# A change to a kernel

A Trainium2 kernel in raw Bass. Each change is traced through the code before it is run; then its result is given, and at the end why.

## The inputs

From the reference program:

~~~python
D_MODEL = 1024
BATCH = 1
SEQ = 256
DEPTH = 1
D_MIX = D_MODEL
D_A = D_MIX // 2
D_B = D_MIX - D_A
A_GROUPS = 8
A_GROUP_DIM = D_A // A_GROUPS
CHUNK = 128
B_HEADS = 8
HEAD_DIM = D_B // B_HEADS
DILATED_BRANCHES = ((128, 1), (512, 4), (2048, 16))
ROPE_THETA = 10000.0
D_IN = 2 * D_A + 3 * D_B
N_KEYS = 128
N_EXPERTS = N_KEYS * N_KEYS
PEER_HEADS = 8
PEER_TOPK = 16
D_KEY = 256
PEER_TOKEN_BLOCK = 128
EPS = 1e-6
DEPTH_2 = 2
CHUNK_2 = 64
QBLOCK = 128
HEAD_DIM_2 = 64
HEADS_A = 8
HEADS_B = 8
WIDTH_A = HEADS_A * HEAD_DIM_2
WIDTH_B = HEADS_B * HEAD_DIM_2
D_MIX_2 = WIDTH_A + WIDTH_B
IDX_HEADS = 8
IDX_DIM = 64
TOPK_MAX = 256
N_BUCKETS = 32
MAX_DISTANCE = 128
ALPHA = (2.0 * DEPTH_2) ** 0.25
DN_BETA = (8.0 * DEPTH_2) ** -0.25
LN_EPS = 1e-5
SPLIT_SIZES = (WIDTH_A, WIDTH_A, WIDTH_A, WIDTH_A,
               WIDTH_B, WIDTH_B, WIDTH_B, WIDTH_B,
               IDX_HEADS * IDX_DIM, IDX_DIM, IDX_HEADS)
N_IN = int(sum(SPLIT_SIZES))
def setup_inputs(seed=0):
    out = dict(first_inputs(seed))
    for name, value in second_inputs(seed + 1).items():
        if name != "x":
            out[name + "_2"] = value
    return out
def setup_inputs(seed=0):
    import zlib
    import numpy as np
    out = dict(_drawn_inputs(seed))
    spreads = {}
    factors = {'ln_v_g': 3.63,
     'ln_v_b': 3.498,
     'b_spatial': 3.227,
     'out_norm_a_g': 3.397,
     'out_norm_b_g': 3.49,
     'norm2_g': 3.085,
     'final_norm_g': 2.819,
     'rel_bias_2': 6.848}
    for name, (base, spread) in spreads.items():
        noise = np.random.default_rng([zlib.crc32(name.encode()), seed]).standard_normal(out[name].shape)
        drawn = base * np.exp(spread * noise) if base else spread * noise
        out[name] = __import__('jax').numpy.asarray(drawn.astype(out[name].dtype))
    for name, factor in factors.items():
        out[name] = (out[name] * factor).astype(out[name].dtype)
    return out
~~~

## The kernel

This version passes the check below. Parts that the changes do not touch are left out, as marked.

~~~python
import math
from contextlib import ExitStack
import numpy as np
import concourse.bass as bass
from concourse import mybir
F32 = mybir.dt.float32
F32R = mybir.dt.float32r
F16 = mybir.dt.float16
U32 = mybir.dt.uint32
ALU = mybir.AluOpType
ACT = mybir.ActivationFunctionType
AX = mybir.AxisListType
P = 128
T = 256
NB = T // P
D = 1024
# ... lines 17 to 19 left out
NK = 128
TOPK = 16
LAYERS = 2
EPS = 1e-6
# ... lines 24 to 28 left out
SLOTS = 3
UNIT = 1024
TD = 224
# ... lines 32 to 39 stand in the diff
DOWN_TURNS = 20
GATE_PARTS = 2
GATE_SCALE = 2.0 ** 14
# ... lines 43 to 49 left out
def constants():
# ... lines 51 to 56 left out
    rows = lambda a: a.reshape(NB, P, -1).transpose(1, 0, 2).reshape(P, -1)
# ... lines 58 to 62 left out
    parts["iota"] = np.tile(np.arange(P), (P, 1))
# ... lines 64 to 83 left out
    return where, np.concatenate([np.asarray(a, np.float32) for a in parts.values()], 1)
EARLY = 2 * NB * HD + NB * T + SPAN
U_IN = 0
U_OUT = U_IN + 20
U_QUERY = U_OUT + 8
U_PEER1 = U_QUERY + 16
U_AMID = U_PEER1 + U_AHEAD
U_DOWN = U_PEER1 + NK
U_LAYER = U_DOWN + NK
UNITS_PER_LAYER = 9 * 4 + 1 + 8
U_KI = [U_LAYER + layer * UNITS_PER_LAYER + 4 for layer in range(LAYERS)]
TURN_AT = 6 * DOWN_TURNS + 2
# ... lines 96 to 107 stand in the diff
def first_plan():
    before = {3: [("relative", 0)], 10: [("turned", 0)], 11: [("scores", 0)], 13: [("scores", 1), ("exps", 0)],
              15: [("probs", 0), ("exps", 1)], 16: [("values", 0), ("moments_v", 0)],
# ... lines 111 to 122 left out
LAYER_GROUPS = ["qI", "kI", "qA", "kA", "qB", "kB", "vB", "vA", "gA", "gB"]
def layer_plan():
    before = {6: [("turn_w", 0)], 7: [("index", 0), ("top", 0)], 9: [("index", 1)], 10: [("bias", 0)],
              14: [("stick_z", 0)], 15: [("stick_z", 1)], 16: [("top", 1), ("stick_exp", 0)], 17: [("stick_exp", 1)],
              18: [("stick_ln", 0)], 19: [("stick_ln", 1)],
              20: [("stick_sp", 0), ("stick_sp", 1)], 21: [("tail", 0)], 22: [("tail", 1)],
              23: [("tail_exp", 0), ("scores", 0)], 24: [("tail_exp", 1)], 25: [("exps", 0)],
              27: [("probs", 0), ("bias", 1)], 28: [("values", 0)], 29: [("scores", 1)],
# ... lines 131 to 138 left out
def amid_after(quad):
    if quad == QUADS - 1:
        return AMID - 1
    j = quad - FIRST_AMID
    return j if 0 <= j < AMID - 1 else None
def finished_before(quad):
# ... lines 145 to 162 stand in the diff
    if g < G_QUERY:
        return U_OUT + 4 * (g - G_OUT + 1)
    if g < G_LAYER:
        return U_QUERY + 4 * (g - G_QUERY + 1)
    layer, j = divmod(g - G_LAYER, G_PER_LAYER)
# ... lines 168 to 174 stand in the diff
        sb = lambda name, shape, dt=F32: ctx.enter_context(nc.sbuf_tensor(name, shape, dt))
        psum = lambda name, shape: ctx.enter_context(nc.psum_tensor(name, shape, F32))
        sem = lambda name: ctx.enter_context(nc.semaphore(name))
# ... lines 178 to 181 left out
        flat = sb("H", [P, NK * T])
        H = flat[:, 0:NK * TD].rearrange("p (a t) -> p a t", t=TD)
# ... lines 184 to 189 left out
        ident, iota, suffix, ones = const("ident"), const("iota"), const("suffix"), const("ones")
# ... lines 191 to 194 left out
        X = sb("X", [P, NB, D])
# ... lines 196 to 199 left out
        RB = sb("RB", [P, T])
# ... lines 201 to 204 left out
        ring = sb("ring", [P, SLOTS, UNIT])
        ringh = sb("ringh", [P, SLOTS, UNIT], F32R)
        ringl = sb("ringl", [P, SLOTS, UNIT], F32R)
        stat = sb("stat", [P, NB, 16])
# ... lines 209 to 220 left out
        GP = sb("GP", [P, GATE_PARTS, T], F16)
        ln_eps = sb("ln_eps", [P, 1])
        at = [0]
        def place(n):
            v = flat[:, at[0]:at[0] + n]
            at[0] += n
            assert at[0] <= NK * T
            return v
        XN = place(2048).rearrange("p (b d) -> p b d", b=NB)
# ... lines 230 to 258 left out
        IXF = place(512).rearrange("p (b n k) -> p b n k", b=NB, n=2 * NH)
        SC = place(256).rearrange("p (b h k) -> p b h k", b=NB, h=NH)
        CI = place(256).bitcast(U32).rearrange("p (b h k) -> p b h k", b=NB, h=NH)
        CH = IX.rearrange("p b (a h) k -> p a b h k", a=2)
        PICK = place(768).rearrange("p (a b n) -> p a b n", a=3, b=NB)
        CWK = QT.rearrange("p n t -> p (n t)").rearrange("p (b h k) -> p b h k", b=NB, h=NH)
# ... lines 265 to 276 stand in the diff
        KW, KD = place(256), PICKT[:, 2, :]
        TM = [place(1024).rearrange("p (b d) -> p b d", b=NB) for _ in range(4)]
        VAT, GAT, VBT, GBT = TM
        Z = place(3072).rearrange("p (h q) -> p h q", h=NH)
        SP_ = place(3072).rearrange("p (h q) -> p h q", h=NH)
        EA = place(3072).rearrange("p (h q) -> p h q", h=NH)
# ... lines 283 to 290 left out
        W4 = psum("W4", [P, 4, 512])
# ... lines 292 to 297 left out
        A8 = A4[:, :, :].rearrange("p b (c t) -> p (b c) t", c=2)
# ... lines 299 to 301 left out
        slot_in = [sem(f"slot_in{n}") for n in range(SLOTS)]
        unit_used = sem("unit_used")
# ... lines 304 to 316 left out
        gmax_ready, gexp_done, pick_ready, pickT_done, pickT_ready = (sem(n) for n in (
            "gmax_ready", "gexp_done", "pick_ready", "pickT_done", "pickT_ready"))
        u_gelu = sem("u_gelu")
        hot_ready, gate_done, gate_act, gate_dve = sem("hot_ready"), sem("gate_done"), sem("gate_act"), sem("gate_dve")
# ... lines 321 to 328 stand in the diff
        r_ready, rb_done, rb_ready, x_back = sem("r_ready"), sem("rb_done"), sem("rb_ready"), sem("x_back")
        end_turned, end_kept = sem("end_turned"), sem("end_kept")
# ... lines 331 to 339 left out
        hi_done, lo_done, tr_lo = sem("hi_done"), sem("lo_done"), sem("tr_lo")
# ... lines 341 to 348 left out
        def _(sp):
            unit = [0]
            def load(src):
                u = unit[0]
                if u >= SLOTS:
                    sp.wait_ge(lo_done, u - SLOTS + 1)
                sp.dma_start(ring[:, u % SLOTS, :], src).then_inc(slot_in[u % SLOTS], 16)
# ... lines 356 to 394 left out
            for tb in range(NB):
                for half in range(2):
                    c = slice(half * 512, (half + 1) * 512)
                    sp.wait_ge(layer_x, 2 * NB * (LAYERS - 1) + 2 * tb + half + 1)
                    sp.dma_start(out[0, tb * P:(tb + 1) * P, c], X[:, tb, c]).then_inc(x_done, 16)
            sp.wait_ge(x_done, 16 * 2 * NB)
        @block.gpsimd
        def _(pool):
            pool.memset(zeros[:], 0.0).then_inc(zero_ready, 1)
            pool.memset(ln_eps[:], LN_EPS).then_inc(eps_set, 1)
            pool.dma_start(gain[:, 0:3, :].rearrange("p a c -> p (a c)"), cols).then_inc(small_in[1], 16)
            pool.dma_start(w_idx[:, :, :, :].rearrange("p l c n -> p (l c n)"), w2_wi).then_inc(late_in, 16)
            pool.dma_start(relb[0:BUCKETS, :], rel_bias).then_inc(late_in, 16)
            def split_low(u):
                slot = u % SLOTS
                pool.wait_ge(hi_done, u + 1)
                pool.tensor_tensor(ringl[:, slot, :], ring[:, slot, :], ringh[:, slot, :].bitcast(F32), ALU.subtract)\
                    .then_inc(lo_done, 1)
            for u in range(U_PEER1):
                split_low(u)
                if u == 0:
                    pool.dma_start(cst_early, consts[:, 0:EARLY]).then_inc(small_in[0], 16)
                if u == SLOTS - 1:
                    pool.dma_start(LV, rows[:, 0:1024]).then_inc(small_in[2], 16)
                    pool.dma_start(bias_s[:], bsT).then_inc(small_in[3], 16)
                if u == 2 * SLOTS:
                    pool.dma_start(WST.rearrange("p g q -> p (g q)"), wsT).then_inc(wst_in, 16)
                    pool.dma_start(keysT.rearrange("p a k -> p (a k)"), skT).then_inc(wst_in, 16)
# ... lines 423 to 433 stand in the diff
                if u == 4 * SLOTS:
# ... lines 435 to 473 stand in the diff
            pool.dma_start(LNW, lng2[0]).then_inc(ln_in, 16)
            pool.wait_ge(lo_done, U_LAYER + SLOTS - 1)
            split_low(U_LAYER + SLOTS - 1)
            pool.wait_ge(skew_out, 16)
            pool.dma_start(BT, bass.AP(skewed.tensor, T - P - 1, [[TABLE, P], [SPAN, NH], [1, 3 * P]])).then_inc(bias_in, 16)
# ... lines 479 to 487 left out
        def _(pe):
            unit = [0]
            grp = [0]
            def used(ins):
                ins.then_inc(unit_used, 1)
# ... lines 493 to 705 left out
            def ahead(i, s):
                pe.wait_ge(lo_done, SLOTS * i + (U_PEER1 + s + 1))
                pe.wait_ge(u_gelu, SLOTS * i + (s + 1))
                up((U_PEER1 + s) % SLOTS, s)
# ... lines 710 to 722 left out
            for q in range(QUADS):
# ... lines 724 to 735 left out
                if j is not None:
                    if j == 0:
                        pe.wait_ge(u_gelu, SLOTS + U_AHEAD)
                    pe.wait_ge(lo_done, U_AMID + j + 1)
# ... lines 740 to 742 left out
            pe.wait_ge(lo_done, U_DOWN + 1)
            pe.wait_ge(hl_done, 1)
            down(U_DOWN % SLOTS, 0, first=True)
            pe.wait_ge(lo_done, U_DOWN + 2)
            pe.wait_ge(hl_done, 2)
            down((U_DOWN + 1) % SLOTS, 1)
            with pe.Fori(0, DOWN_TURNS) as i:
                for n in range(2, 8):
                    pe.wait_ge(lo_done, 6 * i + (U_DOWN + n + 1))
                    pe.wait_ge(hl_done, 6 * i + (n + 1))
                    down((U_DOWN + n) % SLOTS, n % 2)
            for n in range(6 * DOWN_TURNS + 2, NK):
                pe.wait_ge(lo_done, U_DOWN + n + 1)
                pe.wait_ge(hl_done, n + 1)
                down((U_DOWN + n) % SLOTS, n % 2, final=n == NK - 1)
                if n == TURN_AT:
                    pe.wait_ge(x_in, 32)
                    for c in range(KC):
                        for tb in range(NB):
# ... lines 762 to 768 stand in the diff
            unit[0] = U_LAYER
            grp[0] = G_LAYER
# ... lines 771 to 935 left out
        def _(act):
            steps = [0]
            squares = [0]
            def step(ins):
                ins.then_inc(act_step, 1)
                steps[0] += 1
                act.wait_ge(act_step, steps[0])
            def rms(tb, src, junk, width, slot):
                step(act.activation(junk, src, ACT.Square, accum_out=stat[:, tb, slot:slot + 1]))
                step(act.activation(stat[:, tb, slot + 1:slot + 2], stat[:, tb, slot:slot + 1], ACT.Copy,
                                    scale=1.0 / width, bias=EPS))
# ... lines 947 to 964 left out
            def transposed_high(n, g, chunks=range(KC), seen=0):
                for at, c in enumerate(chunks, seen):
                    act.wait_ge(tr_done, KC // 2 * n + at // 2 + 1)
                    scale = 1.0 if g is None else gain[:, g, c:c + 1]
# ... lines 969 to 980 left out
            for step_name, arg in first_plan():
# ... lines 982 to 1001 left out
                elif step_name == "exps":
                    act.wait_ge(att_max, arg + 1)
                    for h in range(NH):
                        sm = (SM, SM1)[arg][:, h, :]
                        last = act.activation(sm, sm, ACT.Exp, bias=nmax[:, arg, h:h + 1],
                                              accum_out=lsum[:, arg, h:h + 1])
# ... lines 1008 to 1031 left out
            for tb in range(NB):
# ... lines 1033 to 1036 left out
                act.activation(stat[:, tb, 7:8], stat[:, tb, 0:1], ACT.Copy, scale=1.0 / D, bias=EPS).then_inc(half_sq, 1)
# ... lines 1038 to 1041 left out
                act.activation(stat[:, tb, 2:3], stat[:, tb, 1:2], ACT.Sqrt).then_inc(sqrt_done, 1)
            split_high(U_QUERY + SLOTS)
            act.wait_ge(kept, NB)
            act.dma_start(x_kept.rearrange("(b p) d -> p b d", p=P), X[:]).then_inc(x_saved, 16)
# ... lines 1046 to 1051 left out
            split_high(U_PEER1 + SLOTS)
            for tb in range(NB):
                act.wait_ge(keys_done, tb + 1)
                act.activation(SS[:, tb, 0:8, :].rearrange("p n k -> p (n k)"),
# ... lines 1056 to 1082 stand in the diff
            act.wait_ge(end_turned, 1)
            act.activation(gain[:, 3, :], A8[:, 4, 0:KC], ACT.Copy).then_inc(end_kept, 1)
            act.wait_ge(rest_in, 16)
            act.wait_ge(pickT_ready, 1)
            act.activation(IOTA, iota, ACT.Copy).then_inc(iota_set, 1)
            def last_hots(quad):
# ... lines 1089 to 1092 left out
                act.wait_ge(hot_abs, (4 - HOTS_BY_VECTOR) * (quad + 1))
                hot = FIRST_HOT[:, quad % 2, HOTS_BY_VECTOR:4, :]
                act.activation(hot, hot, ACT.Relu, scale=-1.0, bias=1.0).then_inc(hot_act, 1)
            def copy_gates(quad):
                c = U_AHEAD + finished_before(quad)
                act.wait_ge(gate_dve, quad + 3)
                act.activation(H[:, c:NK, 4 * quad:4 * quad + 4],
                               W4[:, quad % 2, :].rearrange("p (t e) -> p e t", t=4)[:, c:NK, :],
                               ACT.Copy, scale=1.0 / GATE_SCALE).then_inc(gate_act, 1)
            act.nop().then_inc(gate_act, 2)
            act.wait_ge(x_saved, 16)
            def column_high(col, part):
                act.wait_ge(h_final, col + 1)
                act.activation(HP[:, part, TD:2 * TD], H[:, bass.ds(col, 1), :].rearrange("p a t -> p (a t)"), ACT.Copy)\
                    .then_inc(hh_done, 1)
            def next_high(unit, slot_count, slot):
# ... lines 1109 to 1130 stand in the diff
                j = amid_after(q)
                if j is not None:
                    gated = gated_before(j)
                    act.wait_ge(unit_used, U_AMID + j + 1)
                    if j >= 2:
                        act.wait_ge(col_done, j - 1)
# ... lines 1137 to 1146 stand in the diff
                    u = U_DOWN + n + SLOTS
                    act.wait_ge(unit_used, 6 * i + (U_DOWN + n + 1))
                    column_high(6 * i + (n + 2), n % 2)
                    next_high(6 * i + (U_DOWN + n + 1), 32 * i + 16 * (u // SLOTS + 1), u % SLOTS)
            step(act.activation(primer[:, 0:1], zeros[:, 0:1], ACT.Sqrt))
            for n in range(6 * DOWN_TURNS, NK - 1):
                u = U_DOWN + n + SLOTS
                act.wait_ge(unit_used, U_DOWN + n + 1)
                if n == TURN_AT:
                    act.wait_ge(hl_done, -(-KC * T // TD))
# ... lines 1157 to 1162 left out
            for p in range(KC // 2 + 1):
                if p < KC // 2 - 1:
                    act.wait_ge(pair_done, p + 1)
                elif p == KC // 2 - 1:
                    act.wait_ge(unit_used, U_LAYER)
                for c in FIRST_CHUNKS[2 * p:2 * p + 2]:
                    act.activation(XTF[:, c, 0:TD], DOWN[c][:, 0:TD], ACT.Copy).then_inc(xt_kept, 1)
# ... lines 1170 to 1179 left out
            for layer in range(LAYERS):
# ... lines 1181 to 1185 left out
                for step_name, arg in layer_plan():
# ... lines 1187 to 1194 left out
                    elif step_name == "out":
# ... lines 1196 to 1209 left out
                        else:
                            for tb in range(NB):
                                scale = 1.0 if layer else stat[:, tb, 3:4]
# ... lines 1213 to 1232 left out
                    elif step_name == "exps":
                        keys = P * (arg + 1)
                        act.wait_ge(att_max, r + 1)
                        for h in range(NH):
                            last = act.activation(SM[:, h, 0:keys], SM[:, h, 0:keys], ACT.Exp, bias=nmax[:, 0, h:h + 1],
                                                  accum_out=lsum[:, 0, h:h + 1])
# ... lines 1239 to 1249 left out
                for tb in range(NB):
                    split_high(U_LAYER + UNITS_PER_LAYER * (layer + 1) + more * 2 * tb)
                    act.wait_ge(mean_out, NB * layer + tb + 1)
                    step(act.activation(MIX[:, tb, :], X[:, tb, :], ACT.Square, bias=stat[:, tb, 10:11],
                                        accum_out=stat[:, tb, 4:5]))
# ... lines 1255 to 1258 left out
        def _(dve):
            steps = [0]
            roots = [0]
            def step(ins):
                ins.then_inc(dve_step, 1)
                steps[0] += 1
                dve.wait_ge(dve_step, steps[0])
# ... lines 1266 to 1270 left out
            def transposed_low(n, g, chunks=range(KC)):
                for at, c in enumerate(chunks):
                    dve.wait_ge(tr_act, high_seen[0] + 2 * (at // 2) + 2)
                    scale = 1.0 if g is None else gain[:, g, c:c + 1]
# ... lines 1275 to 1290 left out
            for step_name, arg in first_plan():
                if step_name == "out" and FIRST_GROUPS[arg] in "qk":
                    dve.wait_ge(small_in[0], 16)
                    dve.wait_ge(unit_used, units_through(arg))
                    for tb in range(NB):
                        src = A4[:, 2 * (arg % 2) + tb, :].rearrange("p (h e c) -> p h e c", h=NH, e=2)
# ... lines 1297 to 1375 left out
            for tb in range(NB):
                for half in range(2):
                    g = G_OUT + half
                    if tb:
                        dve.wait_ge(unit_used, U_OUT + OUT_ORDER.index((half, 1)) + 1)
# ... lines 1381 to 1386 left out
                dve.scalar_tensor_tensor(out=stat[:, tb, 1:2], in0=stat[:, tb, 4:5], scalar=1.0 / D, in1=stat[:, tb, 7:8],
                                         op0=ALU.mult, op1=ALU.add).then_inc(mean_in, 1)
                if tb:
                    dve.wait_ge(grp_free[G_OUT % 2], 2 * (G_OUT // 2 + 1))
                    dve.wait_ge(grp_free[(G_OUT + 1) % 2], 2 * ((G_OUT + 1) // 2 + 1))
                    dve.nop().then_inc(kept, NB)
# ... lines 1393 to 1401 stand in the diff
                dve.tensor_copy(QT[:, 4 * n + 2:4 * n + 4, :], A8[:, 4 * (g % 2) + 2:4 * (g % 2) + 4, :])\
                    .then_inc(grp_free[g % 2], 1)
            for tb in range(NB):
# ... lines 1405 to 1411 stand in the diff
                for k in range(n):
                    last = dve.max(values(k)[:, 0:8], src(k))
                step(last)
                for k in range(n):
                    dve.max_index(indices(k)[:, 0:8], values(k)[:, 0:8], src(k))
                for k in range(n):
                    last = dve.match_replace(work(k), values(k)[:, 0:8], src(k), -GONE)
                step(last)
                for k in range(n):
                    last = dve.max(values(k)[:, 8:16], work(k))
                step(last)
# ... lines 1423 to 1429 stand in the diff
                pairs = V16[:, tb, :, :].rearrange("p (h a) k -> p h a k", a=2)
                step(dve.tensor_copy(SECOND, pairs[:, :, 1, :]))
                step(dve.tensor_tensor(CAND[:, tb, :, :].rearrange("p h (i j) -> p h i j", i=TOPK),
                                       pairs[:, :, 0, :].unsqueeze(3).broadcast_to([P, NH, TOPK, TOPK]),
                                       SECOND.unsqueeze(2).broadcast_to([P, NH, TOPK, TOPK]), ALU.add))
                top16(lambda n: SC[:, tb, n, :], lambda n: CI[:, tb, n, :], lambda n: CAND[:, tb, n, :],
                      lambda n: CWK[:, tb, n, :], NH)
                dve.tensor_tensor(PICK[:, 2, tb, :].rearrange("p (h k) -> p h k", h=NH), SC[:, tb, :, :],
                                  SC[:, tb, :, 0:1].broadcast_to([P, NH, TOPK]), ALU.subtract).then_inc(gmax_ready, 1)
# ... lines 1439 to 1442 left out
                for a in range(2):
                    step(dve.tensor_tensor(EQ, CF[:, a, tb, :, :].unsqueeze(3).broadcast_to([P, NH, TOPK, TOPK]),
                                           iota[:, 0:TOPK].unsqueeze(1).unsqueeze(1).broadcast_to([P, NH, TOPK, TOPK]),
# ... lines 1446 to 1487 stand in the diff
                first, s = 4 * quad, quad % 2
                for n in range(4):
                    tt = slice(first + n, first + n + 1)
                    dve.scalar_tensor_tensor(out=GATED_HOT[:, s, n, :, :],
                                             in0=IOTA.unsqueeze(1).broadcast_to([P, GATE_PARTS, P]), scalar=PICKT[:, 1, tt],
# ... lines 1493 to 1498 left out
            def apply_gates(quad):
                c = U_AHEAD + finished_before(quad)
                if c > U_AHEAD:
                    dve.wait_ge(col_done, c - U_AHEAD)
                h = H[:, 0:c, 4 * quad:4 * quad + 4]
                dve.scalar_tensor_tensor(out=h, in0=W4[:, quad % 2, :].rearrange("p (t e) -> p e t", t=4)[:, 0:c, :],
                                         scalar=1.0 / GATE_SCALE, in1=h, op0=ALU.mult, op1=ALU.mult).then_inc(gate_dve, 1)
            def finish_amid(j):
                col, gated = U_AHEAD + j, gated_before(j)
# ... lines 1508 to 1517 left out
            dve.wait_ge(u_gelu, SLOTS + U_AHEAD)
            for q in range(QUADS):
                dve.wait_ge(gate_done, q + 1)
                apply_gates(q)
                if q + 2 < QUADS:
# ... lines 1523 to 1534 stand in the diff
                    .then_inc(lo_done, 1)
            def column_low(col, part):
                dve.wait_ge(hh_done, col + 1)
                dve.tensor_tensor(HP[:, part, 0:TD], H[:, col, :], HP[:, part, TD:2 * TD].bitcast(F32), ALU.subtract)\
# ... lines 1539 to 1547 stand in the diff
                        .then_inc(gath_used, 1)
            dve.wait_ge(gate_dve, 2 + QUADS)
            dve.wait_ge(col_done, AMID - 1)
            dve.nop().then_inc(h_final, NK - 1)
# ... lines 1552 to 1556 left out
            dve.wait_ge(lo_done, U_DOWN + SLOTS)
# ... lines 1558 to 1591 left out
            for layer in range(LAYERS):
# ... lines 1593 to 1596 left out
                for step_name, arg in layer_plan():
# ... lines 1598 to 1629 left out
                    elif step_name == "top":
                        sco = SCO[:, :, 0:keys]
                        for k in range(N_PICK):
                            src, dst = sco[:, (k + 1) % 2, :], sco[:, k % 2, :]
# ... lines 1634 to 1689 left out
                    elif step_name in ("gate_a", "gate_b"):
                        if step_name == "gate_a":
                            dve.wait_ge(stick_out, NB * (layer + 1))
                            g, gate, c = g0 + LAYER_GROUPS.index("gA"), GAT, slice(0, 512)
                        else:
                            dve.wait_ge(att_out, NB * (layer + 2))
                            g, gate, c = g0 + LAYER_GROUPS.index("gB"), GBT, slice(512, 1024)
# ... lines 1697 to 1704 left out
                def add_half(tb, half):
                    g = g0 + 10 + half
                    c = slice(half * 512, (half + 1) * 512)
                    dve.scalar_tensor_tensor(out=X[:, tb, c], in0=X[:, tb, c], scalar=ALPHA,
                                             in1=A4[:, 2 * (g % 2) + tb, :], op0=ALU.mult, op1=ALU.add,
                                             accum_out=stat[:, tb, 8 + half:9 + half]).then_inc(grp_free[g % 2], 1)
                for tb in range(NB):
                    add_half(tb, 0)
                for tb in range(NB):
# ... lines 1714 to 1728 left out
                    for half in range(2):
                        c = slice(half * 512, (half + 1) * 512)
                        dve.scalar_tensor_tensor(out=X[:, tb, c], in0=XN[:, tb, c], scalar=stat[:, tb, 6:7], in1=LNB[:, c],
                                                 op0=ALU.mult, op1=ALU.add).then_inc(layer_x, 1)
def _groups(w, n):
    return w.reshape(4, 2, P, n, 512).transpose(3, 0, 2, 1, 4).reshape(n, 4, P, UNIT)
def kernel(**inputs):
# ... lines 1736 to 1741 left out
    w2 = a["w_in_2"]
    starts = [4096, 0, 512, 2048, 2560, 3072, 1024, 1536, 3584]
    host = {
        "x": a["x"],
# ... lines 1746 to 1753 stand in the diff
        "w_in": _groups(a["w_in"][0], 5),
# ... lines 1755 to 1761 stand in the diff
                            for w in w2]),
        "w2_wi": _np.stack([w[:, 4672:4680].reshape(KC, P, NH).transpose(1, 0, 2) for w in w2], 1).reshape(P, -1),
        "w_out2": _np.stack([_groups(w, 2) for w in a["w_out_2"]]),
        "lng2": _np.broadcast_to(_np.concatenate([a["ln_g_2"], a["ln_b_2"]], 1)[:, None, :], (LAYERS, P, 2 * D)),
# ... lines 1766 to 1779 left out
~~~

## The check

Each version is built for the chip and then run in the instruction-level simulator with its race detector on. The run must end, and the outputs must be finite and agree with the reference within bounds. A version can fail by a data race, a semaphore race, a deadlock, NaN or inf, wrong values, a read of memory that it has not written, or a refusal by the build. The simulator fills memory that was never written with NaN and refuses most reads of bytes that still belong to an earlier tile.

## Change 1, to the kernel above

~~~diff
--- before.py
+++ after.py
@@ -32,8 +32,9 @@
 TS = T - TD
 HP_END = 2 * TD + TS
 U_AHEAD = 75
-BEFORE_PICKS = 39
-LOWS_BY_POOL = 42
+BEFORE_PICKS = 45
+LOWS_BEFORE_PICKS = 60
+STAGE = 15
 QUADS = TD // 4
 AMID = NK - U_AHEAD
 FIRST_AMID = 1
@@ -96,12 +97,10 @@
 FOLD_AT = TURN_AT + 2
 FIRST_CHUNKS = [4, 5, 6, 7, 0, 1, 2, 3]
 FIRST_COLUMN = [7, 6, 0, 1, 3, 5, 2, 4]
-PICK_ORDER = (1, 0)
 GROUPS = P // TS
 GATHERS = NK // GROUPS
 GATHER_SLOTS = 3
-DOTS_AT_ONCE = 3
-DOTS_AHEAD = DOTS_AT_ONCE + (U_AHEAD - LOWS_BY_POOL) // 2
+FIRST_ADDED = 26
 G_OUT, G_QUERY, G_LAYER, G_PER_LAYER = 5, 7, 11, 12
 FIRST_GROUPS = ["q", "k", "v", "v_a", "u_a"]
 FIRST_COLUMNS = (2, 3, 4, 1, 0)
@@ -145,18 +144,9 @@
     return min(max(0, quad - FIRST_AMID - 1), AMID - 1)
 def gated_before(j):
     return TD if j == AMID - 1 else 4 * min(FIRST_AMID + j + 2, QUADS)
-def dot_after(quad):
-    k, r = divmod(quad - 2, 4)
-    return DOTS_AHEAD + k if r == 0 and k >= 0 and DOTS_AHEAD + k < GATHERS else None
-def gathered_after(n):
-    if n < 2:
-        return DOTS_AHEAD + n + 1
-    k, r = divmod(n - 6, 4)
-    g = DOTS_AHEAD + GATHER_SLOTS + k
-    return g if r == 0 and k >= 0 and g < GATHERS + GATHER_SLOTS else None
 def added_after(col):
-    k, r = divmod(col, 3)
-    return GATHERS + k if r == 2 and k < GATHERS else None
+    k, r = divmod(col - FIRST_ADDED, 3)
+    return k if r == 0 and 0 <= k < GATHERS else None
 def units_through(g):
     if g < G_OUT:
         return U_IN + 4 * (g + 1)
@@ -168,7 +158,7 @@
     return U_LAYER + layer * UNITS_PER_LAYER + (4 if j == 0 else 4 * j + 1)
 def seat(h):
     return (h % 2) * (NH // 2) + h // 2
-def program(nc, x, consts, cols, rows, wsT, bsT, skT, w_in, w_out, w_query, exp_u, exp_u_rows, exp_v, w2, w2_ki, w2_wi, w_out2,
+def program(nc, x, consts, cols, rows, wsT, bsT, skT, w_in, w_out, w_query, exp_u, exp_v, w2, w2_ki, w2_wi, w_out2,
             lng2, rel_bias, scratch, skewed, x_kept, out):
     where, _ = constants()
     with ExitStack() as ctx:
@@ -265,12 +255,12 @@
         assert at[0] <= NK * TD
         at[0] = NK * TD
         GATHERED = [place(D) for _ in range(GATHER_SLOTS)]
-        XB = place(D)
-        ACC = XB
-        GAIN_ROW = GATHERED[0]
-        E = GATHERED[2].bitcast(U32)[:, 0:P]
-        IDX = RB[:, 0:32].bitcast(U32)
-        ZD, GQ, GA, SEL = (RB[:, 32 * n:32 * n + 32] for n in range(1, 5))
+        ACC = place(D)
+        TAIL = ACC[:, 0:2 * STAGE * TS].rearrange("p (s c t) -> p s c t", s=2, c=STAGE)
+        EF, E = GATHERED[1][:, 0:P], GATHERED[2].bitcast(U32)[:, 0:2 * P].rearrange("p (a n) -> p a n", a=2)
+        IDX = RB[:, 0:64].bitcast(U32).rearrange("p (a n) -> p a n", a=2)
+        ZD, GQ, GA, SEL = (RB[:, 32 * n:32 * n + 32] for n in range(2, 6))
+        tail_h = nc.dram_tensor("tail_h", (P, NK * TS), F32, kind="Internal").ap()
         at[0] = shared_end
         FT = [place(1024).rearrange("p (c t) -> p c t", c=4) for _ in range(5)]
         QIT, QAT, KAT, QBT, KBT = FT
@@ -321,8 +311,8 @@
         hot_act, hot_abs = sem("hot_act"), sem("hot_abs")
         col_done = sem("col_done")
         h_final, xt_kept, v_done, v_back, end_gain = (sem(n) for n in ("h_final", "xt_kept", "v_done", "v_back", "end_gain"))
-        row_in, xb_set, xb_in, idx_set, idx_in, gq_in, zd_gelu = (sem(n) for n in (
-            "row_in", "xb_set", "xb_in", "idx_set", "idx_in", "gq_in", "zd_gelu"))
+        idx_set, idx_in, gq_in, tail_set, tail_out, zd_in = (sem(n) for n in (
+            "idx_set", "idx_in", "gq_in", "tail_set", "tail_out", "zd_in"))
         gath_in = [sem(f"gath_in{n}") for n in range(GATHER_SLOTS)]
         gath_used = sem("gath_used")
         r1_ready, pair_done = sem("r1_ready"), sem("pair_done")
@@ -423,11 +413,6 @@
                     pool.dma_start(GF[:], bass.AP(rows.tensor, D, [[P, KC], [1, P]])).then_inc(end_gain, 16)
                 if u == 3 * SLOTS:
                     pool.dma_start(cst[:, P:], consts[:, EARLY + P:]).then_inc(rest_in, 16)
-                    pool.dma_start(GAIN_ROW[P - TS:P, :], rows[P - TS:P, 2048:3072]).then_inc(row_in, 16)
-                if u == U_QUERY + 2 * SLOTS:
-                    pool.wait_ge(xb_set, 1)
-                    for q in range(GROUPS - 1):
-                        pool.dma_start(XB[q * TS:(q + 1) * TS, :], XB[P - TS:P, :]).then_inc(xb_in, 16)
                 if u == SLOTS:
                     pool.wait_ge(rel_out, 1)
                     pool.dma_start(scratch, relrow[0:NH, :]).then_inc(bias_out, 16)
@@ -435,39 +420,31 @@
                     pool.wait_ge(bias_out, 16)
                     pool.dma_start(bass.AP(skewed.tensor, 0, [[TABLE + 1, P], [1, TABLE]]),
                                    bass.AP(scratch.tensor, 0, [[0, P], [1, TABLE]])).then_inc(skew_out, 16)
-            def gather(g):
-                if g >= GATHER_SLOTS:
-                    pool.wait_ge(gath_used, g - GATHER_SLOTS + 1)
-                table = exp_u_rows if g < GATHERS else exp_v.rearrange("a b d -> (a b) d")
-                j = g % GATHERS
-                pool.indirect_dma_start(GATHERED[g % GATHER_SLOTS], None, table,
-                                        bass.IndirectOffsetOnAxis(IDX[:, j:j + 1], axis=0))\
-                    .then_inc(gath_in[g % GATHER_SLOTS], 16)
-            for u in range(U_PEER1, U_PEER1 + LOWS_BY_POOL):
+            for u in range(U_PEER1, U_PEER1 + LOWS_BEFORE_PICKS):
                 split_low(u)
-                if u == U_PEER1 + LOWS_BY_POOL - 12:
-                    pool.wait_ge(idx_set, 1)
-                    for q in range(GROUPS):
-                        pool.dma_start(IDX[q * TS:(q + 1) * TS, :], E[P - TS:P, q * GATHERS:(q + 1) * GATHERS])\
-                            .then_inc(idx_in, 16)
-                if u == U_PEER1 + LOWS_BY_POOL - 8:
-                    pool.wait_ge(idx_in, 16 * GROUPS)
-                    pool.wait_ge(xb_in, 16 * (GROUPS - 1))
-                    for g in range(GATHER_SLOTS):
-                        gather(g)
+            pool.wait_ge(idx_set, 1)
+            for q in range(GROUPS):
+                pool.dma_start(IDX[q * TS:(q + 1) * TS, :, :], E[P - TS:P, :, q * GATHERS:(q + 1) * GATHERS]).then_inc(idx_in, 16)
             pool.wait_ge(pick_ready, NB)
             for q in range(GROUPS):
                 pool.dma_start(GQ[q * TS:(q + 1) * TS, :], PICK[P - TS:P, 2, 1, q * GATHERS:(q + 1) * GATHERS])\
                     .then_inc(gq_in, 16)
-            for g in range(GATHER_SLOTS, DOTS_AHEAD + 1):
+            for u in range(U_PEER1 + LOWS_BEFORE_PICKS, U_DOWN + SLOTS):
+                split_low(u)
+            def gather(g):
+                if g >= GATHER_SLOTS:
+                    pool.wait_ge(gath_used, g - GATHER_SLOTS + 1)
+                pool.indirect_dma_start(GATHERED[g % GATHER_SLOTS], None, exp_v.rearrange("a b d -> (a b) d"),
+                                        bass.IndirectOffsetOnAxis(IDX[:, 0, g:g + 1], axis=0))\
+                    .then_inc(gath_in[g % GATHER_SLOTS], 16)
+            pool.wait_ge(idx_in, 16 * GROUPS)
+            for g in range(GATHER_SLOTS):
                 gather(g)
-            pool.wait_ge(lo_done, U_AMID)
-            for u in range(U_AMID, U_DOWN + SLOTS):
-                split_low(u)
-                g = gathered_after(u - U_AMID)
-                if g is not None:
-                    gather(g)
-            for g in range(GATHERS + GATHER_SLOTS, 2 * GATHERS):
+            pool.wait_ge(tail_out, 16 * -(-NK // STAGE))
+            for g in range(GATHERS):
+                pool.indirect_dma_start(ZD[:, g:g + 1], None, bass.AP(tail_h.tensor, 0, [[1, P * NK * TS], [1, 1]]),
+                                        bass.IndirectOffsetOnAxis(IDX[:, 1, g:g + 1], axis=0)).then_inc(zd_in, 16)
+            for g in range(GATHER_SLOTS, GATHERS):
                 gather(g)
             pool.wait_ge(unit_used, U_LAYER)
             pool.dma_start(FG, rows[:, 1024:2048]).then_inc(ln_in, 16)
@@ -762,7 +739,7 @@
                             pe.matmul(DOWN[c][:, TD + tb * P:TD + (tb + 1) * P], X[:, tb, c * P:(c + 1) * P], ident,
                                       start=False, stop=False, skip_group_check=True)
                 if n == FOLD_AT:
-                    pe.wait_ge(gath_used, 2 * GATHERS)
+                    pe.wait_ge(gath_used, GATHERS)
                     for c in range(KC):
                         pe.matmul(DOWN[c][:, 2 * TD:HP_END], ACC[:, c * P:(c + 1) * P], SEL, start=False, stop=False,
                                   skip_group_check=True)
@@ -1056,27 +1033,37 @@
                                (W4, A4)[tb][:, 0:2, :].rearrange("p a b -> p (a b)"), ACT.Copy).then_inc(keys_act, 1)
             act.nop().then_inc(u_gelu, SLOTS)
             step(act.activation(primer[:, 0:1], zeros[:, 0:1], ACT.Gelu_apprx_tanh))
-            def ahead_high(i, col):
-                u = U_PEER1 + col
-                act.wait_ge(slot_in[u % SLOTS], 16 * i + 16 * (u // SLOTS + 2))
+            def ahead_high(col):
+                u = U_PEER1 + col + SLOTS
+                act.wait_ge(slot_in[u % SLOTS], 16 * (u // SLOTS + 1))
                 act.activation(ringh[:, u % SLOTS, :], ring[:, u % SLOTS, :], ACT.Copy).then_inc(hi_done, 1)
-            def ahead_gelu(i, col):
-                act.activation(H[:, bass.ds(SLOTS * i + col, 1), :].rearrange("p a t -> p (a t)"), W4[:, col % SLOTS, 0:TD],
-                               ACT.Gelu_apprx_tanh).then_inc(u_gelu, 1)
-            def ahead(i, col):
-                act.wait_ge(unit_used, SLOTS * i + (U_PEER1 + col + 1))
-                ahead_high(i, col)
-                ahead_gelu(i, col)
+            def tail_gelu(col, src):
+                n, c = divmod(col, STAGE)
+                if c == 0 and n >= 2:
+                    act.wait_ge(tail_out, 16 * (n - 1))
+                act.activation(TAIL[:, n % 2, c, :], src[:, TD:T], ACT.Gelu_apprx_tanh).then_inc(tail_set, 1)
+            def keep_tail(n):
+                cols = min(STAGE, NK - n * STAGE)
+                act.wait_ge(tail_set, n * STAGE + cols)
+                act.dma_start(tail_h[:, n * STAGE * TS:(n * STAGE + cols) * TS],
+                              TAIL[:, n % 2, 0:cols, :].rearrange("p c t -> p (c t)")).then_inc(tail_out, 16)
+            def ahead_gelu(col):
+                tail_gelu(col, W4[:, col % SLOTS, :])
+                act.activation(H[:, col, :], W4[:, col % SLOTS, 0:TD], ACT.Gelu_apprx_tanh).then_inc(u_gelu, 1)
+            def ahead(col):
+                act.wait_ge(unit_used, U_PEER1 + col + 1)
+                ahead_high(col)
+                if col and col % STAGE == 0:
+                    keep_tail(col // STAGE - 1)
+                ahead_gelu(col)
             act.activation(HP[:, :, 2 * TD:HP_END], zeros[:, 0:TS].unsqueeze(1).broadcast_to([P, 2, TS]), ACT.Copy)
-            with act.Fori(0, BEFORE_PICKS // SLOTS) as i:
-                for s in range(SLOTS):
-                    ahead(i, s)
-            for n, tb in enumerate(PICK_ORDER):
-                act.wait_ge(gmax_ready, n + 1)
+            for col in range(BEFORE_PICKS):
+                ahead(col)
+            for tb in range(NB):
+                act.wait_ge(gmax_ready, tb + 1)
                 act.activation(PICK[:, 2, tb, :], PICK[:, 2, tb, :], ACT.Exp).then_inc(gexp_done, 1)
-            with act.Fori(0, (U_AHEAD - BEFORE_PICKS) // SLOTS - 1) as i:
-                for s in range(SLOTS):
-                    ahead(i, BEFORE_PICKS + s)
+            for col in range(BEFORE_PICKS, U_AHEAD - SLOTS):
+                ahead(col)
             act.wait_ge(pickT_done, 1)
             act.activation(PICKT[:, 0:2, :].rearrange("p a t -> p (a t)"), A8[:, 0:2, :].rearrange("p a t -> p (a t)"), ACT.Copy)\
                 .then_inc(pickT_ready, 1)
@@ -1109,22 +1096,19 @@
                 act.wait_ge(unit_used, unit)
                 act.wait_ge(slot_in[slot], slot_count)
                 act.activation(ringh[:, slot, :], ring[:, slot, :], ACT.Copy).then_inc(hi_done, 1)
-            ahead(0, U_AHEAD - 3)
+            ahead(U_AHEAD - 3)
             last_hots(0)
-            ahead(0, U_AHEAD - 2)
+            ahead(U_AHEAD - 2)
             last_hots(1)
             act.wait_ge(unit_used, U_PEER1 + U_AHEAD)
-            ahead_gelu(0, U_AHEAD - 1)
-            ahead_high(0, U_AHEAD - 1)
+            ahead_gelu(U_AHEAD - 1)
+            ahead_high(U_AHEAD - 1)
             act.wait_ge(gq_in, 16 * GROUPS)
             for q in range(QUADS):
                 act.wait_ge(gate_done, q + 1)
                 if q + 2 < QUADS:
                     last_hots(q + 2)
                 copy_gates(q)
-                if q == QUADS - 4:
-                    act.wait_ge(gath_used, GATHERS)
-                    act.activation(ZD, ZD, ACT.Gelu_apprx_tanh).then_inc(zd_gelu, 1)
                 if q == QUADS - 1:
                     column_high(0, 0)
                     column_high(1, 1)
@@ -1137,10 +1121,14 @@
                     if gated < TD:
                         act.activation(H[:, U_AHEAD + j, gated:TD], W4[:, 2 + j % 2, gated:TD], ACT.Gelu_apprx_tanh)\
                             .then_inc(rest_gelu, 1)
+                    if (U_AHEAD + j) % STAGE == 0:
+                        keep_tail((U_AHEAD + j) // STAGE - 1)
+                    tail_gelu(U_AHEAD + j, W4[:, 2 + j % 2, :])
                     act.activation(TG[:, j % 2, 0:gated], W4[:, 2 + j % 2, 0:gated], ACT.Gelu_apprx_tanh)\
                         .then_inc(amid_gelu, 1)
                     u = U_AMID + j + SLOTS
                     next_high(u - SLOTS + 1, 16 * (u // SLOTS + 1), u % SLOTS)
+            keep_tail(NK // STAGE)
             act.dma_start(X[:], x_kept.rearrange("(b p) d -> p b d", p=P)).then_inc(x_in, 16)
             with act.Fori(0, DOWN_TURNS) as i:
                 for n in range(6):
@@ -1393,9 +1381,6 @@
                 r = inverse_root(tb, 0)
                 dve.tensor_scalar(XN[:, tb, :], X[:, tb, :], r, None, ALU.mult).then_inc(rows_ready, 1)
             transposed_low(3, 1)
-            dve.wait_ge(row_in, 16)
-            dve.tensor_tensor(XB[P - TS:P, :], XN[P - TS:P, 1, :], GAIN_ROW[P - TS:P, :], ALU.mult).then_inc(xb_set, 1)
-            dve.tensor_reduce(SEL, ident.rearrange("p (q i) -> p i q", q=GROUPS), AX.X, ALU.add)
             for n in range(4):
                 g = G_QUERY + n
                 dve.wait_ge(unit_used, units_through(g))
@@ -1405,7 +1390,11 @@
                 dve.wait_ge(keys_done, tb + 1)
                 dve.tensor_copy(SS[:, tb, 8:16, :].rearrange("p n k -> p (n k)"),
                                 (W4, A4)[tb][:, 2:4, :].rearrange("p a b -> p (a b)")).then_inc(keys_dve, 1)
+            dve.tensor_reduce(SEL, ident.rearrange("p (q i) -> p i q", q=GROUPS), AX.X, ALU.add)
             dve.wait_ge(rest_in, 16)
+            step(dve.scalar_tensor_tensor(out=EF, in0=ident, scalar=1.0, in1=iota, op0=ALU.mult, op1=ALU.mult,
+                                          accum_out=stat[:, 0, 15:16]))
+            step(dve.tensor_scalar(stat[:, 0, 15:16], stat[:, 0, 15:16], -float(P - TS), None, ALU.add))
             dve.wait_ge(keys_act, NB)
             dve.wait_ge(keys_dve, NB)
             def top16(values, indices, src, work, n):
@@ -1423,7 +1412,7 @@
                 for k in range(n):
                     last = dve.max_index(indices(k)[:, 8:16], values(k)[:, 8:16], work(k))
                 step(last)
-            for tb in PICK_ORDER:
+            for tb in range(NB):
                 top16(lambda n: V16[:, tb, n, :], lambda n: IX[:, tb, n, :], lambda n: SS[:, tb, n, :],
                       lambda n: WK[:, tb, n, :], 2 * NH)
                 dve.tensor_copy(IXF[:, tb, :, :], IX[:, tb, :, :])
@@ -1446,42 +1435,25 @@
                                            ALU.is_equal))
                     step(dve.tensor_tensor(EQ, EQ, idx[:, :, a, :].unsqueeze(2).broadcast_to([P, NH, TOPK, TOPK]), ALU.mult))
                     step(dve.tensor_reduce(PICK[:, a, tb, :], EQ.rearrange("p h k j -> p (h k) j"), AX.X, ALU.add))
-                if tb:
-                    dve.scalar_tensor_tensor(out=E[P - TS:P, :], in0=PICK[P - TS:P, 0, tb, :], scalar=float(NK),
-                                             in1=PICK[P - TS:P, 1, tb, :], op0=ALU.mult, op1=ALU.add).then_inc(idx_set, 1)
-            def dot(g):
-                dve.wait_ge(gath_in[g % GATHER_SLOTS], 16 * (g // GATHER_SLOTS + 1))
-                rows_in = GATHERED[g % GATHER_SLOTS]
-                dve.scalar_tensor_tensor(out=rows_in, in0=rows_in, scalar=1.0, in1=XB, op0=ALU.mult, op1=ALU.mult,
-                                         accum_out=ZD[:, g:g + 1]).then_inc(gath_used, 1)
-            dve.wait_ge(xb_in, 16 * (GROUPS - 1))
-            for g in range(DOTS_AT_ONCE):
-                dot(g)
-            for n, tb in enumerate(PICK_ORDER):
-                dve.wait_ge(gexp_done, n + 1)
+            mine = slice(P - TS, P)
+            step(dve.scalar_tensor_tensor(out=EF[mine, :], in0=PICK[mine, 0, 1, :], scalar=float(NK), in1=PICK[mine, 1, 1, :],
+                                          op0=ALU.mult, op1=ALU.add))
+            dve.tensor_copy(E[mine, 0, :], EF[mine, :])
+            dve.tensor_scalar(E[mine, 1, :], EF[mine, :], float(TS), stat[mine, 0, 15:16], ALU.mult, ALU.add).then_inc(idx_set, 1)
+            for tb in range(NB):
+                dve.wait_ge(gexp_done, tb + 1)
                 gk = PICK[:, 2, tb, :].rearrange("p (h k) -> p h k", h=NH)
                 step(dve.tensor_reduce(gs[:, tb, 0, :], gk, AX.X, ALU.add))
                 step(dve.reciprocal(gs[:, tb, 1, :], gs[:, tb, 0, :]))
                 dve.tensor_tensor(gk, gk, gs[:, tb, 1, :].unsqueeze(2).broadcast_to([P, NH, TOPK]), ALU.mult)\
                     .then_inc(pick_ready, 1)
-            def gates_split():
-                dve.wait_ge(pickT_done, 1)
-                for a in range(GATE_PARTS):
-                    scale = 1.0 if a else GATE_SCALE
-                    step(dve.tensor_scalar(GP[:, a, :], A8[:, 2, :], scale, None, ALU.mult))
-                    if a + 1 < GATE_PARTS:
-                        step(dve.scalar_tensor_tensor(out=A8[:, 2, :], in0=A8[:, 2, :], scalar=scale, in1=GP[:, a, :],
-                                                      op0=ALU.mult, op1=ALU.subtract))
-            dve.wait_ge(lo_done, U_PEER1 + LOWS_BY_POOL)
-            for u in range(U_PEER1 + LOWS_BY_POOL, U_AMID):
-                dve.wait_ge(hi_done, u + 1)
-                dve.tensor_tensor(ringl[:, u % SLOTS, :], ring[:, u % SLOTS, :], ringh[:, u % SLOTS, :].bitcast(F32),
-                                  ALU.subtract).then_inc(lo_done, 1)
-                n = u - U_PEER1 - LOWS_BY_POOL
-                if n % 2:
-                    dot(DOTS_AT_ONCE + n // 2)
-                if u == U_AMID - SLOTS:
-                    gates_split()
+            dve.wait_ge(pickT_done, 1)
+            for a in range(GATE_PARTS):
+                scale = 1.0 if a else GATE_SCALE
+                step(dve.tensor_scalar(GP[:, a, :], A8[:, 2, :], scale, None, ALU.mult))
+                if a + 1 < GATE_PARTS:
+                    step(dve.scalar_tensor_tensor(out=A8[:, 2, :], in0=A8[:, 2, :], scalar=scale, in1=GP[:, a, :],
+                                                  op0=ALU.mult, op1=ALU.subtract))
             dve.wait_ge(pickT_ready, 1)
             dve.nop().then_inc(gate_dve, 2)
             def hots(quad):
@@ -1523,12 +1495,6 @@
                     hots(q + 2)
                 if FIRST_AMID < q < FIRST_AMID + AMID:
                     finish_amid(q - FIRST_AMID - 1)
-                if dot_after(q) is not None:
-                    dot(dot_after(q))
-                if q == QUADS - 2:
-                    dve.wait_ge(zd_gelu, 1)
-                    dve.wait_ge(gq_in, 16 * GROUPS)
-                    dve.tensor_tensor(GA, ZD, GQ, ALU.mult)
             def next_low(unit, slot):
                 dve.wait_ge(hi_done, unit)
                 dve.tensor_tensor(ringl[:, slot, :], ring[:, slot, :], ringh[:, slot, :].bitcast(F32), ALU.subtract)\
@@ -1539,9 +1505,14 @@
                     .then_inc(hl_done, 1)
             def add_gathered(g):
                 dve.wait_ge(gath_in[g % GATHER_SLOTS], 16 * (g // GATHER_SLOTS + 1))
-                dve.wait_ge(gath_used, g)
-                rows_in, gate = GATHERED[g % GATHER_SLOTS], GA[:, g - GATHERS:g - GATHERS + 1]
-                if g == GATHERS:
+                rows_in, gate = GATHERED[g % GATHER_SLOTS], GA[:, g:g + 1]
+                if g == 0:
+                    dve.wait_ge(gq_in, 16 * GROUPS)
+                    dve.wait_ge(zd_in, 16 * GATHERS)
+                    step(dve.tensor_tensor(GA, ZD, GQ, ALU.mult))
+                else:
+                    dve.wait_ge(gath_used, g)
+                if g == 0:
                     dve.tensor_scalar(ACC, rows_in, gate, None, ALU.mult).then_inc(gath_used, 1)
                 else:
                     dve.scalar_tensor_tensor(out=ACC, in0=rows_in, scalar=gate, in1=ACC, op0=ALU.mult, op1=ALU.add)\
@@ -1746,8 +1717,7 @@
         "consts": constants()[1],
         "cols": _np.concatenate([columns(a["norm1_g"][0]), columns(a["norm2_g"][0]),
                                  columns(_np.concatenate([a["out_norm_a_g"][0], a["out_norm_b_g"][0]]))], 1),
-        "rows": _np.broadcast_to(_np.concatenate([a["ln_v_g"][0], a["ln_v_b"][0], a["final_norm_g"], a["norm2_g"][0]]),
-                                 (P, 3072)),
+        "rows": _np.broadcast_to(_np.concatenate([a["ln_v_g"][0], a["ln_v_b"][0], a["final_norm_g"]]), (P, 2048)),
         "wsT": a["w_spatial"][0].transpose(2, 0, 1).reshape(P, NH * P),
         "bsT": a["b_spatial"][0].T,
         "skT": a["sub_keys"][0].transpose(2, 0, 1).reshape(P, 2 * NK),
@@ -1755,7 +1725,6 @@
         "w_out": _groups(a["w_out"][0], 2),
         "w_query": _groups(a["w_query"][0], 4),
         "exp_u": a["expert_u"][0].reshape(NK, NK, KC, P).transpose(1, 3, 2, 0).reshape(NK, P, KC * P),
-        "exp_u_rows": a["expert_u"][0],
         "exp_v": a["expert_v"][0].reshape(NK, NK, D),
         "w2": _np.stack([_groups(_np.concatenate([w[:, s:s + 512] for s in starts], 1), 9) for w in w2]),
         "w2_ki": _np.stack([_np.concatenate([w[:, 4608:4672]] * 2, 1).reshape(KC, P, P).transpose(1, 0, 2).reshape(P, UNIT)
~~~

### Trace

1. Hunks in order.
- Constants: BEFORE_PICKS 39→45, LOWS_BEFORE_PICKS=60, STAGE=15, FIRST_ADDED=26; dot helpers removed, `added_after` rewritten.
- Signature: `exp_u_rows` dropped. Layout: XB becomes ACC, overlaid by TAIL; EF lies in GATHERED[1], E in GATHERED[2]; IDX, ZD, GQ, GA, SEL are re-cut in RB; DRAM `tail_h` is added.
- Semaphores: row_in, xb_set, xb_in, zd_gelu go; tail_set, tail_out, zd_in come.
- Pool: all low splits are on Pool, indices are copied, `exp_v` rows are gathered, and 32 one-element gathers fill ZD.
- PE: fold waits `gath_used` 32. ACT: loops unrolled, with `tail_gelu` and `keep_tail`. DVE: dots and low splits removed, EF/E computed, `add_gathered` renumbered. Host: rows narrowed to 2048.

2. Space. TAIL needs 2*15*32 = 960 floats and ACC has 1024. The tail of `flat` runs from 128*224 = 28672 to 32768, exactly 4*1024 for three GATHERED buffers and ACC. RB has 256 columns; SEL ends at 192. E needs 256 of 1024 columns. All fit.

3. Does the one-element gather address the right value? The host layout `transpose(1, 3, 2, 0)` makes the unit the second key and the output partition the first key. `tail_h` is `(P, NK*TS)`, so the flat address is (i*128 + j)*32 + t. DVE forms EF = i*128 + j and E[:,1] = EF*32 + stat. The stat comes from `accum_out` of ident*iota, which is p, minus 96; on partitions 96 to 127 that is 0 to 31. Token 128+p minus 224 gives the same t. The largest value is below 2^19, exact in fp32. The constant `iota` is waited for by `dve.wait_ge(rest_in, 16)`. The arithmetic is right.

4. Are EF and E read before they are overwritten? `idx_set` is incremented by the last DVE instruction that reads EF, Pool waits for it, copies E, and waits `idx_in` 64 for all four copies before the first gather. GATHERED[1] and [2] are thus free by then. Whether there are older users of the columns above 28672 rests partly on left-out lines.

5. Do the low splits stall? Pool splits units U_PEER1+0 to +59, then waits `idx_set` and `pick_ready`. Split 59 needs the high part of that unit, from `ahead_high(56)`. ACT reaches column 56 after both `gmax_ready` waits and both Exp instructions. DVE needs nothing from Pool's splits to give `gmax_ready`, `idx_set` and `pick_ready`. ACT column 60 needs Pool's split 60, which follows `pick_ready`, already obtainable. No cycle. The slot counts of `ahead_high`, `16 * (u // SLOTS + 1)` with u = U_PEER1+col+3, are the plain load count of that slot.

6. Is A8 safe after the DVE move? `gates_split` became inline and still waits `pickT_done`. It works on A8[:,2], in A4 bank 1, while ACT reads A8[:,0:2], in bank 0. Different banks do not collide.

7. Tail stores. `tail_gelu` writes half n%2 of TAIL and `keep_tail(n)` stores it: `act.dma_start(tail_h[...], TAIL[:, n % 2, ...]).then_inc(tail_out, 16)`. Before it, `act.wait_ge(tail_set, n * STAGE + cols)` orders ACT's own writes. For the last stage n = 8, cols = 8 and the wait is 128, with 128 increments. Stores: 9, total 144, and Pool waits `16 * -(-NK // STAGE)` = 144. That total wait is sound.

8. Reuse of the halves is guarded by `act.wait_ge(tail_out, 16 * (n - 1))`. Which stores are outstanding there? Run it.
- Column 15: `ahead(15)` calls `keep_tail(0)` (store 0 issued), then `tail_gelu(15)` has n = 1, no wait.
- Columns 16 to 29: no wait on `tail_out`.
- Column 30: `ahead(30)` first calls `keep_tail(1)`, which waits only `tail_set` 30 and issues store 1 on the same semaphore. Then `tail_gelu(30)`, n = 2, c = 0, waits `tail_out` 16.

At this wait both store 0 and store 1 have been issued, neither having been waited for. Each adds 16, so 16 can be reached by store 1's increments, or by a mix, while store 0 still reads half 0. The ACT write that follows goes into exactly that half.

9. Does issue on one queue close it? The Trainium skill (DMA: Bandwidth & Descriptors) says completion is not FIFO per issuing engine, and that two transfers in flight on one semaphore can let a wait for the first pass on the second's early completions; one semaphore per in-flight slot is its remedy. Here one semaphore serves both halves. At column 45 the wait is 32 with store 2 issued beforehand; at column 75, in the amid loop, `keep_tail(4)` again precedes the wait for 64. Every reuse has the shape. No printed instruction between columns 15 and 30 waits for store 0. By contrast `slot_in` and `gath_in` are arrays by slot, and `idx_in`, `gq_in`, `zd_in` are awaited only at their full totals. The wait at column 30 remains ambiguous.

10. Remaining places. `add_gathered(0)` waits `zd_in` 512, all 32 gathers, before ACC overwrites TAIL; Pool issued those after `tail_out` 144, so ACC is safe. `added_after` puts g = 0 at column 26 and g = 31 at 119; the fold at 124 waits `gath_used` 32. The reads `src[:, TD:T]` need PE to write columns 224 to 255 of the bank; `up` is left out, so that stays open. Whether the picks' buffers start above 45*224 is also left out.

11. Weighing. Index arithmetic, space, splits and the ZD path hold. The fault met first is the column-30 wait on `tail_out`, which different DMA increments can satisfy, with a possible overwrite of half 0 behind it. The forecast is a semaphore race; the chief doubt is whether the detector takes the two stores on ACT's queue as ordered.

Verdict before the run: it fails with a semaphore race (chance of passing: 29 in 100).

### Result

The version failed with a semaphore race.

~~~text
SemaphoreRace: Activation (I-7641) waits for semaphore $167 tail_out >= 16, which can be met by Activation (I-7562) (incremented it to 16) and also by Activation (I-7639) (incremented it to 32): on hardware the wait may pass after either.
~~~

## Trying a fix

Step 8 found it: I-7562 is store 0 (count 16), I-7639 store 1 (count 32), and I-7641 the column-30 wait for `tail_out` 16. Each half of `TAIL` needs its own semaphore, counted per half, with Pool waiting for both totals.

~~~diff
--- before.py
+++ after.py
@@ -312,6 +312,7 @@
         col_done = sem("col_done")
         h_final, xt_kept, v_done, v_back, end_gain = (sem(n) for n in ("h_final", "xt_kept", "v_done", "v_back", "end_gain"))
-        idx_set, idx_in, gq_in, tail_set, tail_out, zd_in = (sem(n) for n in (
-            "idx_set", "idx_in", "gq_in", "tail_set", "tail_out", "zd_in"))
+        idx_set, idx_in, gq_in, tail_set, zd_in = (sem(n) for n in (
+            "idx_set", "idx_in", "gq_in", "tail_set", "zd_in"))
+        tail_out = [sem(f"tail_out{n}") for n in range(2)]
         gath_in = [sem(f"gath_in{n}") for n in range(GATHER_SLOTS)]
         gath_used = sem("gath_used")
@@ -441,5 +442,6 @@
             for g in range(GATHER_SLOTS):
                 gather(g)
-            pool.wait_ge(tail_out, 16 * -(-NK // STAGE))
+            for s in range(2):
+                pool.wait_ge(tail_out[s], 16 * ((-(-NK // STAGE) + 1 - s) // 2))
             for g in range(GATHERS):
                 pool.indirect_dma_start(ZD[:, g:g + 1], None, bass.AP(tail_h.tensor, 0, [[1, P * NK * TS], [1, 1]]),
@@ -1041,5 +1043,5 @@
                 n, c = divmod(col, STAGE)
                 if c == 0 and n >= 2:
-                    act.wait_ge(tail_out, 16 * (n - 1))
+                    act.wait_ge(tail_out[n % 2], 16 * (n // 2))
                 act.activation(TAIL[:, n % 2, c, :], src[:, TD:T], ACT.Gelu_apprx_tanh).then_inc(tail_set, 1)
             def keep_tail(n):
@@ -1047,5 +1049,5 @@
                 act.wait_ge(tail_set, n * STAGE + cols)
                 act.dma_start(tail_h[:, n * STAGE * TS:(n * STAGE + cols) * TS],
-                              TAIL[:, n % 2, 0:cols, :].rearrange("p c t -> p (c t)")).then_inc(tail_out, 16)
+                              TAIL[:, n % 2, 0:cols, :].rearrange("p c t -> p (c t)")).then_inc(tail_out[n % 2], 16)
             def ahead_gelu(col):
                 tail_gelu(col, W4[:, col % SLOTS, :])
~~~

Stage n waits for the n // 2 earlier stores of its own half, and the next store on that semaphore is issued only after that wait, so no uncounted increment can meet it. Nine stores split five and four, so Pool waits for 80 and 64. One semaphore more is needed. The remaining risk lies in left-out code: whether `up` writes columns 224 to 255, and what earlier used `GATHERED[1]`. A pass is the likelier outcome. Chance of passing: 77 in 100.

The patched version passed the check.

The run confirms that per-half counting removes the race, and that the left-out doubts of the forecast raise nothing in the check; the patched version was not run on a chip. The patch cures the fault, at the price of one semaphore, and gives up no overlap. "Each half of `TAIL` needs its own semaphore" is too strong: waiting for store 0 before issuing store 1 would also do, with less overlap. No other printed place shows the slip.

## Why change 1 failed

For a wait for at least a count, an increment that it does not count is safe when it is ordered after the wait or after the increments counted; store 1's is ordered after neither. That rule is settled from the tools' source, and the message agrees. Before the change these stores did not exist, so nothing had to be protected. On a chip the GELU could overwrite half 0 while store 0 still reads it, giving wrong ZD values (not run).

The trace in hindsight. The forecast was right, and steps 8 and 9 decided it. Three sentences are too broad. Step 1 says that all low splits are on Pool, yet `next_low` still splits on DVE in the down phase. Step 5 says that DVE needs nothing from Pool's splits to give `pick_ready`, yet DVE first waits `gexp_done`, which ACT gives only after column 44 and so after Pool's split 44. Those splits precede Pool's wait for `pick_ready`, so there is still no cycle. Step 8 says that store 1's increments alone can reach 16 while store 0 still reads half 0. By the Trainium skill (DMA: Bandwidth & Descriptors) two copies of 128 partitions on ACT's queue use the same 16 engines, and within one ring store 1's increment comes after store 0's reads; only the mix that step 8 also names, with some engines ahead of others, lets the wait pass while half 0 is still read. The result settles the doubt in step 11 whether the detector takes the two stores on ACT's queue as ordered: it does not. Steps 4 and 10 left open the older users of the tail columns, `up`'s columns 224 to 255 and the picks' buffers; they rest on left-out lines. The patched version's pass, not run on a chip, shows no fault there.

To carry over. For a wait for at least a count, look for the increments of that semaphore which the wait does not count, and check that each is ordered after the wait or after the increments it counts. In a double-buffered DMA store, a next store on the same semaphore that is issued before the wait, and without waiting for the older store, is ordered after neither, so the count does not name the store that finished.
